# A change to a kernel

A Trainium2 kernel in Tile. Each change is traced through the code before it is run; then its result is given, and at the end why.

## The inputs

From the reference program:

~~~python
D_MODEL = 1024
BATCH = 1
SEQ = 1024
DEPTH = 2
DEC_BATCH = 1
DEC_SEQ = 32
PAST_LEN = 512
CHUNK = 64
N_A_LAYERS = DEPTH // 2
N_B_LAYERS = DEPTH - N_A_LAYERS
D_RNN = 1408
N_RG_BLOCKS = 16
RG_BLOCK = D_RNN // N_RG_BLOCKS
CONV_W = 4
LRU_C = 8.0
N_HEADS = 16
N_KV_HEADS = 4
HEAD_DIM = 64
GROUP = N_HEADS // N_KV_HEADS
WINDOW = 128
WINDOW_CHUNKS = WINDOW // CHUNK
ROPE_THETA = 10000.0
EPS = 1e-6
kernel_name = "yoco_rglru_swa_sink_stream_step"
_drawn_inputs = setup_inputs
def setup_inputs(seed: int = 0) -> dict:
    key = jax.random.key(seed)
    ks = jax.random.split(key, 32)
    f32 = jnp.float32
    nrm = lambda k, shape, s: jax.random.normal(k, shape, f32) * s
    u = jax.random.uniform(ks[20], (N_A_LAYERS, D_RNN), f32, 0.9, 0.999)
    a0 = u ** (1.0 / LRU_C)
    lru_lambda = jnp.log(a0) - jnp.log1p(-a0)
    return {
        "x_prompt": nrm(ks[0], (BATCH, SEQ, D_MODEL), 1.0),
        "x_sample": nrm(ks[1], (DEC_BATCH, DEC_SEQ, D_MODEL), 1.0),
        "state_conv": nrm(ks[2], (N_A_LAYERS, DEC_BATCH, CONV_W - 1, D_RNN), 1.0),
        "state_rnn": nrm(ks[3], (N_A_LAYERS, DEC_BATCH, D_RNN), 0.5),
        "cache_k": nrm(ks[4], (DEC_BATCH, WINDOW, N_KV_HEADS, HEAD_DIM), 1.0),
        "cache_v": nrm(ks[5], (DEC_BATCH, WINDOW, N_KV_HEADS, HEAD_DIM), 1.0),
        "norm_pre_a": 1.0 + nrm(ks[6], (N_A_LAYERS, D_MODEL), 0.02),
        "w_in_a": nrm(ks[7], (N_A_LAYERS, D_MODEL, 2 * D_RNN), D_MODEL ** -0.5),
        "conv_w_a": nrm(ks[8], (N_A_LAYERS, CONV_W, D_RNN), CONV_W ** -0.5),
        "conv_b_a": nrm(ks[9], (N_A_LAYERS, D_RNN), 0.01),
        "w_gate_r": nrm(ks[10], (N_A_LAYERS, N_RG_BLOCKS, RG_BLOCK, RG_BLOCK), RG_BLOCK ** -0.5),
        "b_gate_r": nrm(ks[11], (N_A_LAYERS, D_RNN), 0.01),
        "w_gate_i": nrm(ks[12], (N_A_LAYERS, N_RG_BLOCKS, RG_BLOCK, RG_BLOCK), RG_BLOCK ** -0.5),
        "b_gate_i": nrm(ks[13], (N_A_LAYERS, D_RNN), 0.01),
        "lru_lambda": lru_lambda,
        "w_out_a": nrm(ks[14], (N_A_LAYERS, D_RNN, D_MODEL), D_RNN ** -0.5),
        "norm_post_a": 1.0 + nrm(ks[15], (N_A_LAYERS, D_MODEL), 0.02),
        "norm_kv": 1.0 + nrm(ks[16], (D_MODEL,), 0.02),
        "w_kv": nrm(ks[17], (D_MODEL, 2 * N_KV_HEADS * HEAD_DIM), D_MODEL ** -0.5),
        "norm_pre_b": 1.0 + nrm(ks[18], (N_B_LAYERS, D_MODEL), 0.02),
        "w_in_b": nrm(ks[19], (N_B_LAYERS, D_MODEL, 2 * N_HEADS * HEAD_DIM), D_MODEL ** -0.5),
        "attn_sinks": nrm(ks[21], (N_B_LAYERS, N_HEADS), 0.5),
        "w_out_b": nrm(ks[22], (N_B_LAYERS, N_HEADS * HEAD_DIM, D_MODEL), (N_HEADS * HEAD_DIM) ** -0.5),
        "norm_post_b": 1.0 + nrm(ks[23], (N_B_LAYERS, D_MODEL), 0.02),
    }
def setup_inputs(seed=0):
    import zlib
    import numpy as np
    out = dict(_drawn_inputs(seed))
    spreads = {}
    factors = {'b_gate_r': 8.0,
     'b_gate_i': 8.0,
     'norm_post_a': 3.101,
     'norm_kv': 2.819,
     'norm_pre_b': 3.649,
     'attn_sinks': 64.0,
     'norm_post_b': 17.281}
    for name, (base, spread) in spreads.items():
        noise = np.random.default_rng([zlib.crc32(name.encode()), seed]).standard_normal(out[name].shape)
        drawn = base * np.exp(spread * noise) if base else spread * noise
        out[name] = __import__('jax').numpy.asarray(drawn.astype(out[name].dtype))
    for name, factor in factors.items():
        out[name] = (out[name] * factor).astype(out[name].dtype)
    return out
~~~

## The kernel

This version passes the check below.

~~~python
from contextlib import ExitStack
import numpy as np
import concourse.bass as bass
import concourse.tile as tile
from concourse import mybir
from concourse.masks import make_identity
F32 = mybir.dt.float32
F32R = mybir.dt.float32r
AF = mybir.ActivationFunctionType
ALU = mybir.AluOpType
AX = mybir.AxisListType
PSUM = bass.MemoryType.PSUM
DRAM = bass.MemoryType.DRAM
P = 128
SEQ, DEC = 1024, 32
TOK = SEQ + DEC
GAP = 3
S0 = SEQ + GAP
W = 1062
EPS = 1e-6
NEG = -1e30
KD = 8
MR = 11
NSA = [(0, 384), (384, 768), (768, W)]
NSB = [(0, 384), (384, 768), (768, TOK)]
OUT = [[(0, 384)], [(384, 768), (SEQ, TOK)], [(768, SEQ)]]
YC = [(0, 384), (384, 800)]
NP_A = 12
BLK = 88
def _neighbours(t):
    left, right = (P * t) % BLK, -(P * (t + 1)) % BLK
    out = []
    if t and left:
        out.append((t - 1, P - left, left))
    if t < MR - 1 and right:
        out.append((t + 1, 0, right))
    return out
PACKED, NATIVE = [], []
for _t in range(MR):
    _n = _neighbours(_t)
    _small = _n if sum(n for _, _, n in _n) <= 64 else [min(_n, key=lambda e: e[2])]
    PACKED.append(_small)
    NATIVE.append(next((s for s, _, _ in _n if s not in [e[0] for e in _small]), None))
def width(parts):
    return sum(c1 - c0 for c0, c1 in parts)
def trunk(tc, A):
    with ExitStack() as ctx:
        _trunk(ctx, tc, tc.nc, A)
def _trunk(ctx, tc, nc, A):
    V, S, G = nc.vector, nc.scalar, nc.gpsimd
    def pool(name, side="left", bufs=1, **kw):
        return ctx.enter_context(tc.tile_pool(name=name, bufs=bufs, side=side, **kw))
    cst = pool("cst")
    dram = ctx.enter_context(tc.tile_pool(name="dram", bufs=1, space=DRAM))
    psctx = ExitStack()
    psum = psctx.enter_context(tc.tile_pool(name="psum", bufs=8, space=PSUM))
    ring = pool("ring")
    def urgent(offset=300):
        return tc.high_priority(offset=offset)
    def pin(i, on=True):
        return tc.keep_in_program_order(i) if on else i
    def bank(name, tag="mm", bufs=None):
        return psum.tile([P, 512], F32, tag=tag, name=name, bufs=bufs or nbank)
    nbank = 8
    GAIN_ACT = ('qA0', 'qB0')
    HI_DVE = ('ina13', 'ina14')
    LO_POOL = ('ina3', 'ina4', 'ina5', 'gate0', 'gate1', 'ob0_0', 'ob0_1', 'ob0_2')
    ones = cst.tile([P, P], F32, name="ones")
    V.memset(ones, 1.0 / 1024.0)
    epst = cst.tile([P, 1], F32, name="epst")
    V.memset(epst, EPS)
    warm = cst.tile([P, 1], F32, name="warm")
    S.activation(warm, epst, AF.Tanh)
    gains = cst.tile([P, 5 * KD], F32, name="gains")
    nc.scalar.dma_start(gains, A["gains"])
    pa = cst.tile([P, MR, NP_A], F32, name="pa")
    convst = cst.tile([P, MR, 2, 3], F32, name="convst")
    rnnst = cst.tile([P, MR, 2], F32, name="rnnst")
    hscr = dram.tile([MR, P, W], F32, name="hscr")
    def g_of(which, k):
        return gains[:, which * KD + k:which * KD + k + 1]
    def split(dst_hi, dst_lo, src, lo_eng=None, hi_dve=False):
        if hi_dve:
            V.tensor_copy(dst_hi, src)
        else:
            S.activation(dst_hi, src, AF.Copy)
        (lo_eng or V).tensor_tensor(dst_lo, src, dst_hi.bitcast(F32), op=ALU.subtract)
    def split_scaled(dst_hi, dst_lo, src, gain):
        S.activation(dst_hi, src, AF.Copy, scale=gain)
        V.scalar_tensor_tensor(dst_lo, src, gain, dst_hi.bitcast(F32), op0=ALU.mult, op1=ALU.subtract)
    def weights(src, kn, name, gain=None):
        out = []
        for k0 in range(0, kn, 4):
            kk = min(4, kn - k0)
            raw = ring.tile([P, 4, P], F32, tag="raw", bufs=4, name=f"raw_{name}_{k0}")
            nc.sync.dma_start(raw[:, :kk, :], src[:, k0:k0 + kk, :])
            if gain is not None and name not in GAIN_ACT:
                with urgent():
                    G.tensor_tensor(raw[:, :kk, :], raw[:, :kk, :],
                                    gains[:, gain * KD + k0:gain * KD + k0 + kk].unsqueeze(2).to_broadcast([P, kk, P]),
                                    op=ALU.mult)
            hi = ring.tile([P, 4, P], F32R, tag="whi", bufs=6, name=f"whi_{name}_{k0}")
            lo = ring.tile([P, 4, P], F32R, tag="wlo", bufs=6, name=f"wlo_{name}_{k0}")
            with urgent():
                if name in GAIN_ACT:
                    for i in range(kk):
                        split_scaled(hi[:, i, :], lo[:, i, :], raw[:, i, :], g_of(gain, k0 + i))
                else:
                    split(hi[:, :kk, :], lo[:, :kk, :], raw[:, :kk, :], G if name in LO_POOL else None, name in HI_DVE)
            out += [(hi[:, i, :], lo[:, i, :]) for i in range(kk)]
        return out
    def mm3(ps, ws, xs, last=True):
        n = len(ws)
        for i, ((wh, wl), (xh, xl)) in enumerate(zip(ws, xs)):
            nc.tensor.matmul(ps, wh, xh, start=i == 0, stop=False)
            nc.tensor.matmul(ps, wh, xl, start=False, stop=False)
            nc.tensor.matmul(ps, wl, xh, start=False, stop=last and i == n - 1)
    def rsqrt_of(dst, sq, tmp_pool, nm, n):
        ps = bank(f"ss_{nm}")
        for i, x in enumerate(sq):
            nc.tensor.matmul(ps[:, :n], ones, x, start=i == 0, stop=i == len(sq) - 1)
        y = tmp_pool(f"y_{nm}")
        t = tmp_pool(f"t_{nm}")
        S.activation(y, ps[:, :n], AF.Abs_reciprocal_sqrt, bias=epst, scale=1.0)
        V.scalar_tensor_tensor(t, ps[:, :n], EPS, y, op0=ALU.add, op1=ALU.mult)
        V.scalar_tensor_tensor(t, t, -0.5, y, op0=ALU.mult, op1=ALU.mult)
        V.scalar_tensor_tensor(dst, t, 1.5, y, op0=ALU.add, op1=ALU.mult)
    xctx = ExitStack()
    xpool = xctx.enter_context(tc.tile_pool(name="xpool", bufs=1, side="left"))
    rs = xpool.tile([P, W], F32, name="rs")
    xhi = [xpool.tile([P, W], F32R, name=f"xhi{k}") for k in range(KD)]
    xlo = [xpool.tile([P, W], F32R, name=f"xlo{k}") for k in range(KD)]
    bctx = ExitStack()
    rows = bctx.enter_context(tc.tile_pool(name="rows", bufs=1, side="right"))
    NROW, NS = 24, 3
    def row(name, dt=F32, w=W + 3):
        return rows.tile([P, W + 3], dt, tag="row", bufs=NROW, name=name)[:, :w]
    wts = {}
    def prep_in(m):
        wts[m] = weights(A["w_in_a"][m], KD, f"ina{m}")
    def x_of(c0, c1):
        return [(xhi[k][:, c0:c1], xlo[k][:, c0:c1]) for k in range(KD)]
    conv, chl, ext, gw, pack = {}, {}, {}, {}, {}
    def branch_mm(t, ns=(0, 1, 2)):
        if t not in ext:
            ext[t] = row(f"ext{t}")
            G.memset(ext[t][:, 0:3], 0.0)
        banks = []
        for n in ns:
            c0, c1 = NSA[n]
            ps = bank(f"br{t}_{n}")
            mm3(ps[:, :c1 - c0], wts[t], x_of(c0, c1))
            banks.append((n, ps))
        return banks
    def branch_evac(t, banks):
        for n, ps in banks:
            c0, c1 = NSA[n]
            with urgent():
                V.tensor_tensor(ext[t][:, 3 + c0:3 + c1], ps[:, :c1 - c0], rs[:, c0:c1], op=ALU.mult)
    def branch_conv(t, n=None):
        c0, c1 = (0, W) if n is None else NSA[n]
        e = ext[t]
        if c0 == 0:
            conv[t] = row(f"conv{t}", w=W)
            chl[t] = (row(f"chi{t}", F32R, W), row(f"clo{t}", F32R, W))
        if c1 == W:
            G.tensor_copy(convst[:, t, 0, :], e[:, SEQ:SEQ + 3])
            G.tensor_copy(convst[:, t, 1, :], e[:, S0 + DEC:S0 + DEC + 3])
            G.tensor_copy(e[:, S0:S0 + 3], pa[:, t, 9:12])
            del ext[t]
        c = conv[t][:, c0:c1]
        V.tensor_scalar(c, e[:, c0:c1], pa[:, t, 0:1], pa[:, t, 4:5], op0=ALU.mult, op1=ALU.add)
        for k in (1, 2, 3):
            V.scalar_tensor_tensor(c, e[:, c0 + k:c1 + k], pa[:, t, k:k + 1], c, op0=ALU.mult, op1=ALU.add)
        split(*(x[:, c0:c1] for x in chl[t]), c)
    accs, sqs, nrm, tails = (row(nm) for nm in ("accs", "sqs", "nrm", "tails"))
    wraw = [ring.tile([P, 4, P], F32, tag="raw", bufs=4, name=f"raw_ina0_{k0}") for k0 in (0, 4)]
    def x_load(n, k):
        c0, c1 = NSA[n]
        st = row(f"xst{n}_{k}", w=2 * (c1 - c0)).rearrange("p (k c) -> p k c", k=2)
        nc.sync.dma_start(st, A["xT"][k:k + 2].rearrange("k p c -> p k c")[:, :, c0:c1])
        return st
    def w_split(key, raws):
        wts[key] = []
        for i, raw in enumerate(raws):
            hi = ring.tile([P, 4, P], F32R, tag="whi", bufs=6, name=f"whi_{key}_{i}")
            lo = ring.tile([P, 4, P], F32R, tag="wlo", bufs=6, name=f"wlo_{key}_{i}")
            split(hi, lo, raw)
            wts[key] += [(hi[:, j, :], lo[:, j, :]) for j in range(4)]
    nc.scalar.dma_start(pa, A["pa"])
    nc.sync.dma_start(wraw[0], A["w_in_a"][0][:, 0:4, :])
    stages = {(0, 0): x_load(0, 0)}
    nc.sync.dma_start(wraw[1], A["w_in_a"][0][:, 4:8, :])
    for k in (2, 4, 6):
        stages[0, k] = x_load(0, k)
    w_split(0, wraw)
    def x_split(n):
        c0, c1 = NSA[n]
        for k in range(KD):
            raw = stages[n, k - k % 2][:, k % 2, :]
            split_scaled(xhi[k][:, c0:c1], xlo[k][:, c0:c1], raw, g_of(0, k))
    def x_squares(n):
        (c0, c1), w = NSA[n], NSA[n][1] - NSA[n][0]
        acc, out = accs[:, c0:c1], [accs[:, c0:c1]]
        for k in range(KD):
            raw = stages[n, k - k % 2][:, k % 2, :]
            if k == 0:
                S.activation(acc, raw, AF.Square)
                continue
            sq = sqs[:, k % 2 * 384:k % 2 * 384 + w] if k < KD - 1 else tails[:, c0:c1]
            S.activation(sq, raw, AF.Square)
            if k < KD - 1:
                G.tensor_tensor(acc, acc, sq, op=ALU.add)
            else:
                out.append(sq)
        return out
    def x_norm(n):
        c0, c1 = NSA[n]
        parts = iter(nrm[:, i * 384:i * 384 + c1 - c0] for i in range(2))
        rsqrt_of(rs[:, c0:c1], sums[n], lambda nm: next(parts), f"a{n}", c1 - c0)
        for m in range(NS):
            branch_evac(m, open_[n][m])
        for m in range(NS):
            branch_conv(m, n)
    sums, open_ = {}, {0: [], 1: [], 2: []}
    for n in range(3):
        x_split(n)
        sums[n] = x_squares(n)
        if n < 2:
            for k in range(0, KD, 2):
                stages[n + 1, k] = x_load(n + 1, k)
        if n:
            x_norm(n - 1)
        for m in range(NS):
            if n == 0 and m:
                prep_in(m)
            open_[n].append(branch_mm(m, (n,)))
    x_norm(2)
    sp = rows.tile([P, 6, MR], F32, name="sp")
    lam = pa[:, :, 7]
    e1, e2, e3, e4 = (sp[:, i, :] for i in range(4))
    nsp, psp = sp[:, 4, :], sp[:, 5, :]
    hb = rows.tile([P, 2, MR], F32, name="hb")
    V.tensor_scalar(e1, lam, -1.0, None, op0=ALU.mult)
    V.tensor_tensor(e2, lam, e1, op=ALU.max)
    S.activation(e2, e2, AF.Exp, scale=-1.0)
    V.tensor_scalar(e3, e2, 2.0, None, op0=ALU.add)
    V.reciprocal(e3, e3)
    V.tensor_tensor(e2, e2, e3, op=ALU.mult)
    V.tensor_tensor(e3, e2, e2, op=ALU.mult)
    V.tensor_scalar(e4, e3, 1.0 / 17.0, 1.0 / 15.0, op0=ALU.mult, op1=ALU.add)
    for d in (13.0, 11.0, 9.0, 7.0, 5.0, 3.0, 1.0):
        V.tensor_tensor(e4, e4, e3, op=ALU.mult)
        V.tensor_scalar(e4, e4, 1.0 / d, None, op0=ALU.add)
    V.tensor_tensor(e4, e4, e2, op=ALU.mult)
    V.tensor_scalar(e4, e4, 2.0, None, op0=ALU.mult)
    V.scalar_tensor_tensor(e4, e1, 0.0, e4, op0=ALU.max, op1=ALU.add)
    V.tensor_scalar(nsp, e4, -4.0, None, op0=ALU.mult)
    V.tensor_scalar(psp, e4, 4.0, None, op0=ALU.mult)
    V.tensor_scalar(hb[:, 0, :], pa[:, :, 5], 0.5, None, op0=ALU.mult)
    V.tensor_scalar(hb[:, 1, :], pa[:, :, 6], 0.5, None, op0=ALU.mult)
    def prep_gate(t):
        gw[t] = weights(A["wg"][t], 4 + 2 * (NATIVE[t] is not None), f"gate{t}")
    def pack_rows(t):
        pk = row(f"pack{t}", F32R, W)
        h, off = sum(n for _, _, n in PACKED[t]), 0
        for s_, r0, n in PACKED[t]:
            for x in range(2):
                (nc.sync if x else nc.scalar).dma_start(pk[x * h + off:x * h + off + n, :].bitcast(F32),
                                                       chl[s_][x][r0:r0 + n, :].bitcast(F32))
            off += n
        pack[t] = (pk, 2 * h)
    def gates(t):
        w = gw.pop(t)
        pk, kp = pack.pop(t)
        ri = []
        for g in range(2):
            r = row(f"g{g}_{t}", w=W)
            ri.append(r)
            ws, src = [w[g]], [t]
            if NATIVE[t] is not None:
                ws.append(w[4 + g])
                src.append(NATIVE[t])
            for n, (c0, c1) in enumerate(NSA):
                ps = bank(f"gt{t}_{g}_{n}")[:, :c1 - c0]
                mm3(ps, ws, [(chl[s][0][:, c0:c1], chl[s][1][:, c0:c1]) for s in src], last=False)
                nc.tensor.matmul(ps, w[2 + g][0][:kp], pk[:kp, c0:c1], start=False, stop=False)
                nc.tensor.matmul(ps, w[2 + g][1][:kp], pk[:kp, c0:c1], start=False, stop=True)
                with urgent():
                    S.activation(r[:, c0:c1], ps, AF.Tanh, bias=hb[:, g, t:t + 1], scale=0.5)
        return ri
    def recur_1(t, ri):
        r, i = ri
        a = row(f"a{t}", w=W)
        S.activation(a, r, AF.Exp, bias=nsp[:, t:t + 1], scale=nsp[:, t:t + 1])
        S.activation(r, r, AF.Tanh, bias=psp[:, t:t + 1], scale=psp[:, t:t + 1])
        u = row(f"u{t}", w=W)
        if t in SQ_POOL:
            G.tensor_tensor(u, a, a, op=ALU.mult)
        else:
            S.activation(u, a, AF.Square)
        G.memset(a[:, S0 - 1:S0], 0.0)
        V.scalar_tensor_tensor(u, u, 1.0, r, op0=ALU.add, op1=ALU.mult)
        c = conv.pop(t)
        V.scalar_tensor_tensor(i, i, 1.0, c, op0=ALU.add, op1=ALU.mult)
        half[t] = (a, i, u)
    def recur_2(t):
        a, i, u = half.pop(t)
        pin(S.activation(u, u, AF.Sqrt), t == 8)
        if t < 7:
            S.activation(warm, u[:, 0:1], AF.Tanh)
        V.scalar_tensor_tensor(i, i, 0.5, u, op0=ALU.mult, op1=ALU.mult)
        G.tensor_copy(i[:, S0 - 1:S0], pa[:, t, 8:9])
        h = u
        V.tensor_tensor_scan(h, a, i, 0.0, ALU.mult, ALU.add)
        G.tensor_copy(rnnst[:, t, 0:1], h[:, SEQ - 1:SEQ])
        G.tensor_copy(rnnst[:, t, 1:2], h[:, S0 + DEC - 1:S0 + DEC])
        nc.scalar.dma_start(hscr[t], h)
    half = {}
    SQ_POOL = (7, 8, 9, 10)
    def recur(t, ri):
        recur_1(t, ri)
        for x in (t,) if t < 8 else (8, 9, 10) if t == 10 else ():
            recur_2(x)
    gq = {}
    def gate_mm(m):
        gq[m] = []
        for n, (c0, c1) in enumerate(NSA):
            ps = bank(f"gb{m}_{n}")
            mm3(ps[:, :c1 - c0], wts[MR + m], x_of(c0, c1))
            gq[m].append(ps)
        del wts[MR + m]
    GATES_AT = ((), (), (), (0,), (1,), (2,), (3,), (4,), (5,), (6,), (7,), (8, 9, 10))
    for t in range(MR):
        if t >= NS:
            branch_evac(t, branch_mm(t))
        wts.pop(t)
        if t >= NS - 2:
            prep_in(t + 2)
        with urgent():
            if t >= NS:
                branch_conv(t)
            if t >= 1:
                pack_rows(t - 1)
                prep_gate(t - 1)
        for i in GATES_AT[t]:
            recur(i, gates(i))
    pack_rows(MR - 1)
    prep_gate(MR - 1)
    gate_mm(0)
    prep_in(MR + 2)
    for t in GATES_AT[MR]:
        recur(t, gates(t))
    nc.scalar.dma_start(A["o_conv"], convst)
    nc.scalar.dma_start(A["o_rnn"], rnnst)
    bctx.close()
    units = ctx.enter_context(tc.tile_pool(name="units", bufs=1, side="right", reuse_waits="tile"))
    NU, NV, NN = 44, 18, 3
    def unit(name, dt=F32, w=384):
        return units.tile([P, 416], dt, tag="u", bufs=NU, name=name)[:, :w]
    def norm_tile(name, w):
        return units.tile([P, 416], F32, tag="n", bufs=NN, name=name)[:, :w]
    def part(name, w):
        if w > 288:
            return unit(name, F32R, w)
        return units.tile([P, 288], F32R, tag="v", bufs=NV, name=name)[:, :w]
    yraw, yhl, hs = {}, {}, {}
    LATE = (9, 10)
    def load_h(m):
        for n, (c0, c1) in enumerate(NSA):
            hs[m, n] = unit(f"h{m}_{n}", w=c1 - c0)
            (nc.sync if m else nc.gpsimd).dma_start(hs[m, n], hscr[m][:, c0:c1])
    def gate_post(m):
        for n, (c0, c1) in enumerate(NSA):
            w, wb = c1 - c0, NSB[n][1] - NSB[n][0]
            ps = gq[m][n]
            h = hs.pop((m, n))
            u = unit(f"u{m}_{n}", w=w)
            t = unit(f"t{m}_{n}", w=w)
            V.tensor_tensor(u, ps[:, :w], rs[:, c0:c1], op=ALU.mult)
            S.activation(t, u, AF.Tanh, scale=0.5)
            V.scalar_tensor_tensor(t, t, 1.0, u, op0=ALU.add, op1=ALU.mult)
            y = unit(f"y{m}_{n}", w=wb) if m in LATE else u[:, :wb]
            if n < 2:
                V.scalar_tensor_tensor(y, t, 0.5, h, op0=ALU.mult, op1=ALU.mult)
            else:
                V.scalar_tensor_tensor(y[:, :256], t[:, :256], 0.5, h[:, :256], op0=ALU.mult, op1=ALU.mult)
                V.scalar_tensor_tensor(y[:, 256:], t[:, 256 + GAP:256 + GAP + DEC], 0.5,
                                       h[:, 256 + GAP:256 + GAP + DEC], op0=ALU.mult, op1=ALU.mult)
            if m in LATE:
                yraw[m, n] = y
            else:
                yhl[m, n] = (part(f"yh{m}_{n}", wb), part(f"yl{m}_{n}", wb))
                split(*yhl[m, n], y)
        del gq[m]
    def prep_outa(gi, m):
        wts[f"{gi}_{m}"] = weights(A["w_out_a"][m], MR, f"outa{gi}_{m}")
    load_h(0)
    for m in range(MR):
        if m + 1 < MR:
            load_h(m + 1)
        if m:
            gate_mm(m)
            if m + 2 < MR:
                prep_in(MR + m + 2)
        if m == MR - 2:
            prep_outa(0, 0)
        gate_post(m)
    xctx.close()
    kctx = ExitStack()
    tabs = kctx.enter_context(tc.tile_pool(name="tabs", bufs=1, side="left", reuse_waits="tile"))
    cos, sin = tabs.tile([P, TOK], F32, name="cos"), tabs.tile([P, TOK], F32, name="sin")
    r1 = tabs.tile([P, TOK], F32, name="r1")
    rc = tabs.tile([P, 3, 9], F32, name="rc")
    nc.scalar.dma_start(cos, A["cos"])
    nc.scalar.dma_start(sin, A["sin"])
    kvp = kctx.enter_context(tc.tile_pool(name="kvp", bufs=1, side="left", reuse_waits="tile"))
    lctx = ExitStack()
    late = lctx.enter_context(tc.tile_pool(name="late", bufs=1, side="left", reuse_waits="tile"))
    NT = 12 + 6 * len(LATE)
    for n in range(3):
        for m in LATE:
            w = NSB[n][1] - NSB[n][0]
            hl = [late.tile([P, 384], F32R, tag="t", bufs=NT, name=f"y{x}{m}_{n}")[:, :w] for x in "hl"]
            split(*hl, yraw.pop((m, n)))
            yhl[m, n] = tuple(hl)
    def tmp(name, w=384):
        return late.tile([P, 384], F32, tag="t", bufs=NT, name=name)[:, :w]
    AHEAD = {(1, 0): 1, (1, 1): 3, (1, 2): 0, (4, 0): 0, (4, 1): 0}
    xn = {}
    x1scr = dram.tile([KD, P, TOK], F32, name="x1scr")
    def load_parts(dst, src, parts):
        o = 0
        for c0, c1 in parts:
            nc.sync.dma_start(dst[:, o:o + c1 - c0], src[:, c0:c1])
            o += c1 - c0
    def post_norm(n, zs, acc, gain):
        if gain == 4:
            src, parts = x1scr, OUT[n]
        else:
            src, parts = A["xT"], [NSB[n]] if n < 2 else [(768, SEQ), (S0, S0 + DEC)]
        w = width(parts)
        rest = [unit(f"res{gain}_{n}_{m}", w=w) for m in range(KD)]
        for m, res in enumerate(rest):
            load_parts(res, src[m], parts)
        yield -1
        r = norm_tile(f"r{gain}_{n}", w)
        rsqrt_of(r, acc, lambda nm: norm_tile(nm, w), f"p{gain}_{n}", w)
        yield -1
        ahead = AHEAD[gain, n]
        def scaled(m):
            if m < KD:
                pin(V.tensor_tensor(zs[m], zs[m], r, op=ALU.mult), gain == 4 or n < 2)
        for m in range(ahead):
            scaled(m)
        for m, res in enumerate(rest):
            scaled(m + ahead)
            V.tensor_tensor(zs[m], zs[m], res, op=ALU.add)
            yield m
    def square_sum(sums, z, key, i, w, up=0):
        q = unit(f"q{key}_{i}", w=w)
        with urgent(up):
            S.activation(q, z, AF.Square)
        if i and i not in TERMS.get(key, ()):
            G.tensor_tensor(sums[0], sums[0], q, op=ALU.add)
        else:
            sums.append(q)
    TERMS = {"p1_2": (7,)}
    def norms_a(n, zs, acc):
        c0, c1 = NSB[n]
        w = c1 - c0
        acc1 = []
        for m in post_norm(n, zs, acc, 1):
            if m >= 0:
                xn[m, n] = (part(f"xh{m}_{n}", w), part(f"xl{m}_{n}", w))
                split(*xn[m, n], zs[m])
                nc.scalar.dma_start(x1scr[m][:, c0:c1], zs[m])
                square_sum(acc1, zs[m], f"x1_{n}", m, w)
            yield
        rsqrt_of(r1[:, c0:c1], acc1, lambda nm: norm_tile(nm, w), f"x1_{n}", w)
        for tab in (cos, sin):
            G.tensor_tensor(tab[:, c0:c1], tab[:, c0:c1], r1[:, c0:c1], op=ALU.mult)
        ps = bank(f"rc{n}")
        for i, t0 in enumerate(range(c0, c1, P)):
            m = min(P, c1 - t0)
            for j, x in enumerate(acc1):
                nc.tensor.matmul(ps[:m, i:i + 1], x[:, t0 - c0:t0 - c0 + m], ones[:, 0:1],
                                 start=j == 0, stop=j == len(acc1) - 1)
        k = (w + P - 1) // P
        full = w // P
        for m, lo_, hi_ in ((P, 0, full), (w % P, full, k)):
            if hi_ > lo_:
                y, t, v = (rc[:m, i, 3 * n + lo_:3 * n + hi_] for i in range(3))
                src = ps[:m, lo_:hi_]
                S.activation(y, src, AF.Abs_reciprocal_sqrt, bias=epst[:m], scale=1.0)
                V.scalar_tensor_tensor(t, src, EPS, y, op0=ALU.add, op1=ALU.mult)
                V.scalar_tensor_tensor(t, t, -0.5, y, op0=ALU.mult, op1=ALU.mult)
                V.scalar_tensor_tensor(v, t, 1.5, y, op0=ALU.add, op1=ALU.mult)
    def pump(steps):
        for i in steps:
            next(na[int(i)], None)
    NORM_AT = ("01", "0000", "0000", "1111", "1111", "", "", "")
    NORM_KV = (("0", "2" * 10), ("1", ""), ("2", ""))
    korder = [k for k in range(MR) if k not in LATE] + list(LATE)
    REUSE = 2
    orders = (list(range(KD)), [m for m in range(KD - 1, KD - 1 - REUSE, -1)] + list(range(KD - REUSE)))
    for gi, (grp, order) in enumerate(zip(((0, 1), (2,)), orders)):
        zs = {n: {} for n in grp}
        acc = {}
        for i, m in enumerate(order):
            if i + 1 < KD and f"{gi}_{order[i + 1]}" not in wts:
                prep_outa(gi, order[i + 1])
            ws = wts[f"{gi}_{m}"]
            if gi == 0 and m >= KD - REUSE:
                wts[f"1_{m}"] = ws
            for n in grp:
                w = NSB[n][1] - NSB[n][0]
                ps = bank(f"oa{m}_{n}")[:, :w]
                mm3(ps, [ws[k] for k in korder], [yhl[k, n] for k in korder])
                z = tmp(f"z{m}_{n}") if gi == 0 else late.tile([P, 288], F32, tag="z", bufs=KD, name=f"z{m}_{n}")
                with urgent(600):
                    S.activation(z, ps, AF.Copy, scale=g_of(1, m))
                zs[n][m] = z
                square_sum(acc.setdefault(n, []), ps, f"p1_{n}", i, w, 600)
            if gi == 1:
                pump(NORM_AT[i])
        if gi == 0:
            na = [norms_a(n, zs[n], acc[n]) for n in grp]
            pump("01")
        else:
            na.append(norms_a(2, zs[2], acc[2]))
    kscr = dram.tile([4, P, 1280], F32, name="kscr")
    vscr = dram.tile([10, P, 512], F32, name="vscr")
    qscr = dram.tile([4, 4, P, TOK], F32, name="qscr")
    ogscr = dram.tile([6, P, TOK], F32, name="ogscr")
    def att_tile(name, shape, dt, tag, bufs):
        return att.tile([P] + shape, dt, tag=tag, bufs=bufs, name=name)
    def kv_tile(name, shape, dt, tag, bufs=1):
        return kvp.tile([P] + shape, dt, tag=tag, bufs=bufs, name=name)
    def quad(name):
        return kv_tile(name, [4, 384], F32R, "quad")
    def x1_of(c0, c1):
        n = next(i for i in range(3) if NSB[i][0] <= c0 < NSB[i][1])
        o = NSB[n][0]
        return [(xn[k, n][0][:, c0 - o:c1 - o], xn[k, n][1][:, c0 - o:c1 - o]) for k in range(KD)]
    def mm3_steps(ps, ws, xs, every=6):
        n, c = len(ws), 0
        for i, ((wh, wl), (xh, xl)) in enumerate(zip(ws, xs)):
            for l, r in ((wh, xh), (wh, xl), (wl, xh)):
                nc.tensor.matmul(ps, l, r, start=c == 0, stop=c == 3 * n - 1)
                c += 1
                if c % every == 0 and c < 3 * n:
                    yield
    def rope(n, wA, wB, nm, norm=None):
        c0, c1 = NSB[n]
        w = c1 - c0
        pa_, pb_ = bank(f"rA{nm}")[:, :w], bank(f"rB{nm}")[:, :w]
        yield from mm3_steps(pa_, wA, x1_of(c0, c1))
        yield
        yield from mm3_steps(pb_, wB, x1_of(c0, c1))
        if norm is not None:
            norm()
        t = [unit(f"rp{i}{nm}", w=w) for i in range(4)]
        for i, (p, tab) in enumerate(((pa_, cos), (pb_, sin), (pb_, cos), (pa_, sin))):
            V.tensor_tensor(t[i], p, tab[:, c0:c1], op=ALU.mult)
        G.tensor_tensor(t[0], t[0], t[1], op=ALU.subtract)
        G.tensor_tensor(t[2], t[2], t[3], op=ALU.add)
        rope_out[nm] = (t[0], t[2])
        yield
    rope_out = {}
    def run(gen):
        for _ in gen:
            pass
    def halves(nm, a, b, w):
        q = quad(f"quad{nm}")
        for i, x in enumerate((a, b)):
            split(q[:, i, :w], q[:, 2 + i, :w], x)
        return q
    def k_block(n, wA, wB, norm):
        nm = f"k{n}"
        c0, c1 = NSB[n]
        run(rope(n, wA, wB, nm, norm))
        a, b = rope_out.pop(nm)
        q = halves(nm, a, b, c1 - c0)
        dst = kscr.rearrange("x p c -> p x c")
        if n < 2:
            nc.sync.dma_start(dst[:, :, c0:c1], q.bitcast(F32))
        else:
            nc.sync.dma_start(dst[:, :, c0:SEQ], q[:, :, :256].bitcast(F32))
            nc.sync.dma_start(dst[:, :, 1152:1184], q[:, :, 256:256 + DEC].bitcast(F32))
            for i, x in enumerate((a, b)):
                nc.sync.dma_start(A["o_k"][i], x[:, 128:256 + DEC])
    def prep_m(key, src, kn, gain):
        wts[key] = weights(src, kn, f"{key}", gain=gain)
    def prep_v():
        out = []
        for i in range(4):
            raw = ring.tile([P, 2, 256], F32, tag="raw", bufs=4, name=f"raw_v{i}")
            nc.sync.dma_start(raw, A["wv"][:, 2 * i:2 * i + 2, :])
            for j in range(2):
                hl = [late.tile([P, 384], F32R, tag="t", bufs=NT, name=f"w{x}_v{i}_{j}")[:, :256] for x in "hl"]
                split_scaled(*hl, raw[:, j, :], g_of(2, 2 * i + j))
                out.append(tuple(hl))
        return out
    def v_pack(nm, src, m, r=None):
        v = kv_tile(f"v{nm}", [4, 2, 64], F32R, "vpk", 2)
        s4 = src.rearrange("p (g d) -> p g d", g=4)
        if r is None:
            split(v[:m, :, 0, :], v[:m, :, 1, :], s4)
        else:
            S.activation(v[:m, :, 0, :], s4, AF.Copy, scale=r)
            V.scalar_tensor_tensor(v[:m, :, 1, :], s4, r, v[:m, :, 0, :].bitcast(F32), op0=ALU.mult, op1=ALU.subtract)
        return v
    def v_block(t, wv):
        m = P if t < 8 else DEC
        ps = bank(f"v{t}")[:m, :256]
        xs = x1_of(t * P, t * P + m)
        for k in range(KD):
            (wh, wl), (xh, xl) = wv[k], xs[k]
            nc.tensor.matmul(ps, xh, wh, start=k == 0, stop=False)
            nc.tensor.matmul(ps, xl, wh, start=False, stop=False)
            nc.tensor.matmul(ps, xh, wl, start=False, stop=k == KD - 1)
        r = rc[:m, 2, t:t + 1]
        v = v_pack(t, ps, m, r)
        nc.sync.dma_start(vscr[t if t < 8 else 9][:m], v[:m].rearrange("p g x d -> p (g x d)").bitcast(F32))
        if t >= 7:
            f = unit(f"vf{t}")
            S.activation(f[:m, :256], ps, AF.Copy, scale=r)
            nc.sync.dma_start(A["o_v"][(t - 7) * P:(t - 7) * P + m], f[:m, :256])
    prep_m("kA", A["w_k"][0], KD, 2)
    prep_m("kB", A["w_k"][1], KD, 2)
    ck = unit("ck")
    nc.scalar.dma_start(ck[:, :256], A["ck"])
    cq = halves("ck", ck[:, :128], ck[:, 128:256], 128)
    nc.scalar.dma_start(kscr.rearrange("x p c -> p x c")[:, :, SEQ:SEQ + 128], cq[:, :, :128].bitcast(F32))
    cv = unit("cv")
    nc.scalar.dma_start(cv[:, :256], A["cv"])
    cvp = v_pack("c", cv[:, :256], P)
    nc.sync.dma_start(vscr[8], cvp.rearrange("p g x d -> p (g x d)").bitcast(F32))
    zero = kv_tile("zero", [512], F32, "oh")
    G.memset(zero, 0.0)
    nc.sync.dma_start(vscr[9][DEC:], zero[:P - DEC])
    nc.scalar.dma_start(kscr.rearrange("x p c -> p x c")[:, :, 1184:1280],
                        zero[:, :384].rearrange("p (x c) -> p x c", x=4))
    ident = cst.tile([P, P], F32, name="ident")
    make_identity(nc, ident)
    mask = kv_tile("mask", [256], F32, "mask")
    V.memset(mask, 0.0)
    V.memset(mask[:64, 192:], NEG)
    V.memset(mask[64:, :64], NEG)
    smask = kv_tile("smask", [256], F32, "smask")
    V.memset(smask, 0.0)
    V.memset(smask[:, 160:], NEG)
    snk = kv_tile("snk", [20], F32, "snk")
    nsnk = kv_tile("nsnk", [20], F32, "nsnk")
    nc.scalar.dma_start(snk, A["snk"])
    V.tensor_scalar(nsnk, snk, -1.0, None, op0=ALU.mult)
    wv = prep_v()
    for n in range(3):
        k_block(n, wts["kA"], wts["kB"], lambda: pump(NORM_KV[n][0]))
        for t in range(3 * n, 3 * n + 3):
            v_block(t, wv)
        pump(NORM_KV[n][1])
    del wts["kA"], wts["kB"]
    psctx.close()
    psum = ctx.enter_context(tc.tile_pool(name="psum_b", bufs=3, space=PSUM, reuse_waits="tile"))
    nbank = 3
    lctx.close()
    actx = ExitStack()
    att = actx.enter_context(tc.tile_pool(name="att", bufs=1, side="left", reuse_waits="tile"))
    QU, KU, VU, SG, TT = {}, {}, {}, {}, {}
    def q_block(g, n):
        nm = f"q{g}_{n}"
        c0, c1 = NSB[n]
        w = c1 - c0
        yield from rope(n, wts[f"qA{g}"], wts[f"qB{g}"], nm)
        a, b = rope_out.pop(nm)
        q = halves(nm, a, b, w)
        nc.sync.dma_start(qscr[g].rearrange("x p c -> p x c")[:, :, c0:c1], q[:, :, :w].bitcast(F32))
        QU[g, n] = att_tile(f"Q{g}_{n}", [4, 384], F32R, "Q", 3)
        if n == 2:
            QS[g] = att_tile(f"QS{g}", [4, DEC], F32R, "QS", 2)
        for x in range(4):
            nc.sync.dma_start(QU[g, n][32 * x:32 * x + 32, :, :w].bitcast(F32),
                              qscr[g, x].rearrange("(h d) c -> d h c", h=4)[:, :, c0:c1])
            if n == 2:
                nc.sync.dma_start(QS[g][32 * x:32 * x + 32].bitcast(F32),
                                  qscr[g, x].rearrange("(h d) c -> d h c", h=4)[:, :, SEQ:])
    ON_ACT = (2, 3)
    OG_AT = ((0, 1, 2), (3, 4, 5), ())
    PER, NORM_B = (6, 6, 6, 7), (2, 1, 1, 2, 2, 2, 0, 0)
    KB0 = (0, 256, 640)
    KB1 = (384, 768, 1280)
    def load_kv(g, n):
        KU[g, n] = att_tile(f"K{g}_{n}", [2, 640], F32R, "K", 2)
        VU[g, n] = att_tile(f"V{g}_{n}", [5, 128], F32R, "V", 2)
        w = KB1[n] - KB0[n]
        for dup in range(2):
            for half in range(2):
                p0 = dup * 64 + half * 32
                nc.sync.dma_start(KU[g, n][p0:p0 + 32, :, :w].bitcast(F32),
                                    kscr.rearrange("(l f) p c -> p l f c", l=2)[32 * g:32 * g + 32, :, half, KB0[n]:KB1[n]])
        t0, t1 = KB0[n] // P, KB1[n] // P
        nc.sync.dma_start(VU[g, n][:, :t1 - t0, :].bitcast(F32),
                            vscr.rearrange("t p c -> p t c")[:, t0:t1, g * 128:g * 128 + 128])
    def gate_block(m, n):
        c0, c1 = NSB[n]
        w = c1 - c0
        ps = bank(f"gB{m}_{n}")[:, :w]
        yield from mm3_steps(ps, wts[f"g{m}"], x1_of(c0, c1))
        t, u = unit(f"sg{m}_{n}", w=w), unit(f"su{m}_{n}", w=w)
        with urgent():
            V.tensor_tensor(u, ps, r1[:, c0:c1], op=ALU.mult)
        S.activation(t, u, AF.Tanh, scale=0.5)
        V.scalar_tensor_tensor(t, t, 1.0, u, op0=ALU.add, op1=ALU.mult)
        SG[m, n] = t
        yield
    QS = {}
    def stage_s(g, j):
        smp = j == 8
        n = 2 if smp else j // 3
        if (g, n) not in KU:
            load_kv(g, n)
        nm = f"{g}_{j}"
        nh, nk = (1 if smp else 4), (1 if j == 0 else 2)
        t0 = 3 if smp else max(j - 1, 0) - KB0[n] // P
        w = nk * P
        ks = slice(t0 * P, t0 * P + 256)
        sm = att_tile(f"sm{nm}", [4, 4], F32, "sm", 4)
        nmax, d, rsum, rl = (sm[:, i, :nh] for i in range(4))
        sk = slice(16 + g, 17 + g) if smp else slice(4 * g, 4 * g + 4)
        msk = smask if smp else mask[:, 256 - w:]
        pt = att_tile(f"P{nm}", [4, 256], F32, "P", 2)
        for h0 in range(0, nh, 2):
            sb = bank(f"S{nm}_{h0}", "S", 2)
            for h in range(h0, min(h0 + 2, nh)):
                q = QS[g].rearrange("p h c -> p (h c)") if smp else QU[g, n][:, h, P * j - NSB[n][0]:P * j - NSB[n][0] + P]
                s = sb[:, (h - h0) * 256:(h - h0) * 256 + 256]
                for hl in range(2):
                    nc.tensor.matmul(s, q, KU[g, n][:, hl, ks], start=hl == 0, stop=hl == 1)
            for h in range(h0, min(h0 + 2, nh)):
                V.tensor_tensor_reduce(pt[:, h, :w], sb[:, (h - h0) * 256:(h - h0) * 256 + w], msk,
                                       -0.125, nsnk[:, sk][:, h:h + 1], op0=ALU.add, op1=ALU.min,
                                       accum_out=nmax[:, h:h + 1])
                S.activation(pt[:, h, :w], pt[:, h, :w], AF.Exp, bias=nmax[:, h:h + 1], scale=-1.0,
                             accum_out=rsum[:, h:h + 1])
        V.tensor_tensor(d, snk[:, sk], nmax, op=ALU.add)
        S.activation(d, d, AF.Exp)
        V.tensor_tensor(rsum, rsum, d, op=ALU.add)
        V.reciprocal(rl, rsum)
        for h in range(nh):
            if h in ON_ACT:
                S.activation(pt[:, h, :w], pt[:, h, :w], AF.Copy, scale=rl[:, h:h + 1])
            else:
                V.tensor_scalar(pt[:, h, :w], pt[:, h, :w], rl[:, h:h + 1], None, op0=ALU.mult)
        return dict(P=pt, nh=nh, nk=nk, t0=t0, n=n, nm=nm, smp=smp)
    def stage_t(st):
        nm, w = st["nm"], st["nh"] * P
        st["p"] = []
        for kt in range(st["nk"]):
            tb = bank(f"T{nm}_{kt}", "T", 2)[:, :w]
            for h in range(st["nh"]):
                nc.tensor.transpose(tb[:, h * P:(h + 1) * P], st["P"][:, h, kt * P:(kt + 1) * P], ident)
            hl = [att_tile(f"p{x}{nm}_{kt}", [512], F32R, "p" + x, 2)[:, :w] for x in "hl"]
            split(*hl, tb)
            st["p"].append(hl)
    def stage_o(g, j, st):
        n, w, nk = st["n"], st["nh"] * P, st["nk"]
        ob = bank(f"O{st['nm']}", "O", 1)[:, :w]
        for kt in range(nk):
            for i, x in enumerate(st["p"][kt]):
                nc.tensor.matmul(ob, VU[g, n][:, st["t0"] + kt, :], x, start=kt + i == 0, stop=kt == nk - 1 and i == 1)
        half = kv_tile(f"oh{st['nm']}", [512], F32, "oh")
        S.activation(half[:64, :w], ob[64:128], AF.Copy)
        q = w // 4
        c0 = 256 if st["smp"] else P * j - NSB[n][0]
        if (g, n) not in TT:
            TT[g, n] = [unit(f"T{g}_{n}_{i}", w=NSB[n][1] - NSB[n][0]) for i in range(2)]
        for h in range(4):
            V.tensor_tensor(TT[g, n][h // 2][64 * (h % 2):64 * (h % 2) + 64, c0:c0 + q],
                            ob[:64, h * q:(h + 1) * q], half[:64, h * q:(h + 1) * q], op=ALU.add)
    ogl = {}
    def finish_og(g, n):
        for i in range(2):
            t, m = TT[g, n][i], 2 * g + i
            V.scalar_tensor_tensor(t, t, 0.5, SG.pop((m, n)), op0=ALU.mult, op1=ALU.mult)
            if g < 3:
                nc.scalar.dma_start(ogscr[m][:, NSB[n][0]:NSB[n][1]], t)
            else:
                ogl[m, n] = t
        del TT[g, n]
    for nm, mi in (("qA0", 0), ("qB0", 1)):
        prep_m(nm, A["w_in_b"][mi], KD, 3)
    for n in range(3):
        run(q_block(0, n))
    def fillers(g):
        for m in (2 * g, 2 * g + 1):
            prep_m(f"g{m}", A["w_in_b"][8 + m], KD, 3)
        for n in range(3):
            for m in (2 * g, 2 * g + 1):
                yield from gate_block(m, n)
            if g == 3:
                for m in OG_AT[n]:
                    load_og(m, 0)
        for m in (2 * g, 2 * g + 1):
            del wts[f"g{m}"]
        if g < 3:
            for x, nm in enumerate("AB"):
                prep_m(f"q{nm}{g + 1}", A["w_in_b"][2 * (g + 1) + x], KD, 3)
            for n in range(3):
                yield from q_block(g + 1, n)
        else:
            yield from out_b(0)
    oghl, zb, accb = {}, {}, {}
    def load_og(m, n):
        w = width(OUT[n])
        oghl[m, n] = (part(f"ogh{m}_{n}", w), part(f"ogl{m}_{n}", w))
        if m < 6:
            raw = unit(f"ogr{m}_{n}", w=w)
            load_parts(raw, ogscr[m], OUT[n])
            split(*oghl[m, n], raw)
            return
        o = 0
        for c0, c1 in OUT[n]:
            i = min(c0 // 384, 2)
            split(*(x[:, o:o + c1 - c0] for x in oghl[m, n]), ogl[m, i][:, c0 - NSB[i][0]:c1 - NSB[i][0]])
            o += c1 - c0
    def prep_outb(n, m):
        if m < KD:
            prep_m(f"ob{n}_{m}", A["w_out_b"][m], KD, None)
    def out_b(n):
        w = width(OUT[n])
        prep_outb(n, 0)
        for m in range(KD):
            if (m, n) not in oghl:
                load_og(m, n)
        zb[n] = []
        accb[n] = []
        for m in range(KD):
            prep_outb(n, m + 1)
            ps = bank(f"obm{m}_{n}")[:, :w]
            yield from mm3_steps(ps, wts.pop(f"ob{n}_{m}"), [oghl[k, n] for k in range(KD)])
            z = unit(f"zb{m}_{n}", w=w)
            square_sum(accb[n], ps, f"p4_{n}", m, w)
            S.activation(z, ps, AF.Copy, scale=g_of(4, m))
            zb[n].append(z)
            if m < 6:
                load_og(m, n + 1)
            if n == 1:
                for k in T_AT[m]:
                    prep_t(k // KD, k % KD)
            yield m
    def norm_b(n):
        for m in post_norm(n, zb[n], accb[n], 4):
            if m >= 0:
                nc.sync.dma_start(A["o_y"][m][:, YC[n][0]:YC[n][1]], zb[n][m])
            yield
    for g in range(4):
        fil = fillers(g)
        per = PER[g]
        todo = [0, 1, 2]
        st = {0: stage_s(g, 0)}
        for j in range(9):
            if j < 8:
                st[j + 1] = stage_s(g, j + 1)
            stage_t(st[j])
            for _ in range(per):
                next(fil, None)
            stage_o(g, j, st.pop(j))
            while todo and j >= (2, 5, 8)[todo[0]] and (2 * g + 1, todo[0]) in SG:
                finish_og(g, todo.pop(0))
        if g == 3:
            break
        run(fil)
        for n in todo:
            finish_og(g, n)
    run(fil)
    for n in todo:
        finish_og(3, n)
    actx.close()
    kctx.close()
    fin = ctx.enter_context(tc.tile_pool(name="fin", bufs=1, side="left", reuse_waits="tile"))
    T_AT = ((), (), (), (0, 1), (2, 3), (4, 5), (6, 7), (14, 15))
    wt = {}
    def fin_tile(name, w, tag, dt=F32, bufs=1):
        return fin.tile([P, w], dt, tag=tag, bufs=bufs, name=name)[:, :w]
    def prep_t(c, k):
        raw = ring.tile([P, 4, P], F32, tag="raw", bufs=4, name=f"raw_t{c}_{k}").rearrange("p a b -> p (a b)")
        nc.sync.dma_start(raw, A["w_out_t"][c, k])
        if c and k < 6:
            wt[c, k] = tuple(ring.tile([P, 4, P], F32R, tag=f"w{x}", bufs=6, name=f"wt{x}{c}_{k}").rearrange("p a b -> p (a b)")
                             for x in ("hi", "lo"))
        else:
            wt[c, k] = tuple(fin_tile(f"wt{x}{c}_{k}", 512, "wt" + x, F32R, 10) for x in "hl")
        split(*wt[c, k], raw)
    def out_t():
        gpost = fin_tile("gpost", 1024, "gpost", bufs=1)
        nc.sync.dma_start(gpost, A["gpost"])
        x1t = fin.tile([P, KD, 256], F32, name="x1t")
        nc.sync.dma_start(x1t, x1scr.rearrange("m p c -> p m c")[:, :, 768:SEQ])
        sm = fin.tile([P, 2, 8], F32, name="smt")
        for m in range(KD):
            if (m, 2) not in oghl:
                load_og(m, 2)
        for k in range(6):
            prep_t(1, k)
        zt = [fin_tile(f"zt{t}", 1024, "zt", bufs=2) for t in range(2)]
        xt = {}
        def residual(t):
            for c in range(2):
                xt[t, c] = bank(f"xt{t}_{c}", "ST"[t], 2)
                for i in range(4):
                    nc.tensor.transpose(xt[t, c][:, i * P:(i + 1) * P], x1t[:, 4 * c + i, t * P:(t + 1) * P], ident)
        for c in range(2):
            for t in range(2):
                ps = bank(f"ot{t}_{c}")
                yield from mm3_steps(ps, [tuple(x[:, t * P:(t + 1) * P] for x in oghl[k, 2]) for k in range(KD)],
                                     [wt[c, k] for k in range(KD)])
                junk = fin_tile(f"junk{t}_{c}", 512, "junk", bufs=1)
                s0, s1, ms, y, r = (sm[:, t, i:i + 1] for i in range(5))
                S.activation(junk, ps, AF.Square, accum_out=s1 if c else s0)
                if c == 0:
                    V.tensor_scalar(s0, s0, 1.0 / 1024.0, EPS, op0=ALU.mult, op1=ALU.add)
                V.tensor_tensor(zt[t][:, c * 512:(c + 1) * 512], ps, gpost[:, c * 512:(c + 1) * 512], op=ALU.mult)
                if c == 1:
                    residual(t)
                    S.activation(y, s1, AF.Abs_reciprocal_sqrt, bias=s0, scale=1.0 / 1024.0)
                    V.tensor_scalar(ms, s1, 1.0 / 1024.0, s0, op0=ALU.mult, op1=ALU.add)
                    V.tensor_scalar(ms, ms, y, y, op0=ALU.mult, op1=ALU.mult)
                    V.tensor_scalar(ms, ms, -0.5, 1.5, op0=ALU.mult, op1=ALU.add)
                    V.tensor_tensor(r, ms, y, op=ALU.mult)
                    for i in range(2):
                        z = zt[t][:, i * 512:(i + 1) * 512]
                        V.scalar_tensor_tensor(z, z, r, xt[t, i], op0=ALU.mult, op1=ALU.add)
                        (nc.scalar if i else nc.sync).dma_start(A["o_yt"][t][:, i * 512:(i + 1) * 512], z)
                yield
    nb = norm_b(0)
    for m in out_b(1):
        if m is not None:
            for _ in range(NORM_B[m]):
                next(nb, None)
    run(nb)
    nb = norm_b(1)
    next(nb)
    for _ in out_t():
        next(nb, None)
    run(nb)
def layout(i):
    f = np.float32
    xp, xs = i["x_prompt"][0], i["x_sample"][0]
    xT = np.zeros((KD, P, W), f)
    xT[:, :, :SEQ] = xp.T.reshape(KD, P, SEQ)
    xT[:, :, S0:S0 + DEC] = xs.T.reshape(KD, P, DEC)
    def mtiles(w):
        k, m = w.shape
        return np.ascontiguousarray(w.reshape(k // P, P, m // P, P).transpose(2, 1, 0, 3))
    def chan(v):
        return v.reshape(-1, P).T
    out = {"xT": xT, "w_in_a": mtiles(i["w_in_a"][0])}
    out["gains"] = np.ascontiguousarray(np.concatenate(
        [chan(v) for v in (i["norm_pre_a"][0], i["norm_post_a"][0], i["norm_kv"], i["norm_pre_b"][0], i["norm_post_b"][0])], axis=1))
    cols = [i["conv_w_a"][0][k] for k in range(4)] + [i["conv_b_a"][0], i["b_gate_r"][0], i["b_gate_i"][0],
            i["lru_lambda"][0], i["state_rnn"][0, 0]] + [i["state_conv"][0, 0, k] for k in range(3)]
    out["pa"] = np.ascontiguousarray(np.stack([chan(v) for v in cols], axis=2))
    wg = np.zeros((MR, P, 3, 2, P), f)
    for g, name in enumerate(("w_gate_r", "w_gate_i")):
        full = np.zeros((MR * P, MR * P), f)
        for b in range(16):
            full[b * BLK:b * BLK + BLK, b * BLK:b * BLK + BLK] = i[name][0, b]
        for t in range(MR):
            cols = slice(t * P, t * P + P)
            wg[t, :, 0, g] = full[cols, cols]
            rows_ = np.concatenate([full[s * P + r0:s * P + r0 + n, cols] for s, r0, n in PACKED[t]])
            wg[t, :2 * len(rows_), 1, g] = np.concatenate([rows_, rows_])
            if NATIVE[t] is not None:
                wg[t, :, 2, g] = full[NATIVE[t] * P:NATIVE[t] * P + P, cols]
    out["wg"] = wg.reshape(MR, P, 6, P)
    out["w_out_a"] = mtiles(i["w_out_a"][0])
    kvw = 256
    kcol = np.arange(kvw).reshape(4, 2, 32).transpose(1, 0, 2).reshape(-1)
    qcol = np.arange(1024).reshape(4, 4, 2, 32).transpose(0, 2, 1, 3).reshape(-1)
    out["w_k"] = mtiles(i["w_kv"][:, :kvw][:, kcol])
    out["wv"] = np.ascontiguousarray(i["w_kv"][:, kvw:].reshape(KD, P, 256).transpose(1, 0, 2))
    out["w_out_b"] = mtiles(i["w_out_b"][0])
    out["w_out_t"] = np.ascontiguousarray(i["w_out_b"][0].reshape(KD, P, 2, 512).transpose(2, 0, 1, 3))
    out["gpost"] = np.ascontiguousarray(np.broadcast_to(i["norm_post_b"][0], (P, 1024)))
    wb = i["w_in_b"][0]
    out["w_in_b"] = mtiles(np.concatenate([wb[:, :1024][:, qcol], wb[:, 1024:]], axis=1))
    out["ck"] = np.ascontiguousarray(i["cache_k"][0].reshape(128, 4, 2, 32).transpose(1, 3, 2, 0).reshape(P, 256))
    out["cv"] = np.ascontiguousarray(i["cache_v"][0].reshape(128, 256))
    sk = i["attn_sinks"][0]
    out["snk"] = np.ascontiguousarray(np.concatenate(
        [np.repeat(sk.reshape(16, 1), P, axis=1).T, np.repeat(sk.reshape(4, 4), 32, axis=1).T], axis=1))
    inv = np.float32(10000.0) ** (-np.arange(32, dtype=f) / np.float32(32))
    pos = np.concatenate([np.arange(SEQ), 512 + np.arange(DEC)]).astype(f)
    ang = (pos[:, None] * inv[None, :].astype(f)).astype(f)
    out["cos"] = np.ascontiguousarray(np.tile(np.cos(ang.astype(np.float64)).astype(f).T, (4, 1)))
    out["sin"] = np.ascontiguousarray(np.tile(np.sin(ang.astype(np.float64)).astype(f).T, (4, 1)))
    return out
_OUTS = {"o_y": (KD, P, 800), "o_yt": (2, P, 1024), "o_conv": (P, MR, 2, 3), "o_rnn": (P, MR, 2), "o_k": (2, P, 160), "o_v": (160, 256)}
def kernel(**inputs):
    import concourse.bacc as bacc
    from concourse.bass_utils import run_bass_kernel_spmd
    arrays = layout({k: np.asarray(v) for k, v in inputs.items()})
    nc = bacc.Bacc("TRN2", target_bir_lowering=False, num_devices=1)
    A = {k: nc.dram_tensor(k, a.shape, mybir.dt.from_np(a.dtype), kind="ExternalInput").ap() for k, a in arrays.items()}
    for k, shape in _OUTS.items():
        A[k] = nc.dram_tensor(k, shape, F32, kind="ExternalOutput").ap()
    with tile.TileContext(nc, schedule_with_timeline_sim=True) as tc:
        trunk(tc, A)
    r = run_bass_kernel_spmd(nc, [arrays], core_ids=[0]).results[0]
    y = r["o_y"].reshape(KD * P, 800).T
    y = np.concatenate([y[:768], r["o_yt"].reshape(256, 1024), y[768:]])
    conv = r["o_conv"].transpose(2, 3, 1, 0).reshape(2, 3, MR * P)
    rnn = r["o_rnn"].transpose(2, 1, 0).reshape(2, MR * P)
    k = np.ascontiguousarray(r["o_k"].reshape(2, 4, 32, 160).transpose(3, 1, 0, 2)).reshape(160, 4, 64)
    v = r["o_v"].reshape(160, 4, 64)
    c = np.ascontiguousarray
    return (y[None, :SEQ], y[None, SEQ:], c(conv[0])[None, None], c(rnn[0])[None, None], c(k[:P])[None], c(v[:P])[None],
            c(conv[1])[None, None], c(rnn[1])[None, None], c(k[P:])[None], c(v[P:])[None])
~~~

## The check

Each version is built for the chip and then run in the instruction-level simulator with its race detector on. The run must end, and the outputs must be finite and agree with the reference within bounds. A version can fail by a data race, a semaphore race, a deadlock, NaN or inf, wrong values, a read of memory that it has not written, or a refusal by the build. The simulator fills memory that was never written with NaN and refuses most reads of bytes that still belong to an earlier tile. Tile gives a tile its slot at its first write; tiles of one tag take their slots in the order in which the code first writes them, while other ready work may be reordered; a deadlock over slots is found when the kernel is built.

## Change 1, to the kernel above

~~~diff
--- before.py
+++ after.py
@@ -315,7 +315,7 @@
         V.tensor_tensor_scan(h, a, i, 0.0, ALU.mult, ALU.add)
         G.tensor_copy(rnnst[:, t, 0:1], h[:, SEQ - 1:SEQ])
         G.tensor_copy(rnnst[:, t, 1:2], h[:, S0 + DEC - 1:S0 + DEC])
-        nc.scalar.dma_start(hscr[t], h)
+        nc.sync.dma_start(hscr[t], h)
     half = {}
     SQ_POOL = (7, 8, 9, 10)
     def recur(t, ri):
@@ -370,15 +370,22 @@
         for n, (c0, c1) in enumerate(NSA):
             hs[m, n] = unit(f"h{m}_{n}", w=c1 - c0)
             (nc.sync if m else nc.gpsimd).dma_start(hs[m, n], hscr[m][:, c0:c1])
+    gut = {}
+    def gate_evac(m, ns=(0, 1, 2)):
+        for n in ns:
+            c0, c1 = NSA[n]
+            w = c1 - c0
+            gut[m, n] = u, t = unit(f"u{m}_{n}", w=w), unit(f"t{m}_{n}", w=w)
+            with urgent():
+                V.tensor_tensor(u, gq[m][n][:, :w], rs[:, c0:c1], op=ALU.mult)
+            S.activation(t, u, AF.Tanh, scale=0.5)
     def gate_post(m):
-        for n, (c0, c1) in enumerate(NSA):
-            w, wb = c1 - c0, NSB[n][1] - NSB[n][0]
-            ps = gq[m][n]
+        for n in range(3):
+            wb = NSB[n][1] - NSB[n][0]
+            if (m, n) not in gut:
+                gate_evac(m, (n,))
+            u, t = gut.pop((m, n))
             h = hs.pop((m, n))
-            u = unit(f"u{m}_{n}", w=w)
-            t = unit(f"t{m}_{n}", w=w)
-            V.tensor_tensor(u, ps[:, :w], rs[:, c0:c1], op=ALU.mult)
-            S.activation(t, u, AF.Tanh, scale=0.5)
             V.scalar_tensor_tensor(t, t, 1.0, u, op0=ALU.add, op1=ALU.mult)
             y = unit(f"y{m}_{n}", w=wb) if m in LATE else u[:, :wb]
             if n < 2:
@@ -395,6 +402,7 @@
         del gq[m]
     def prep_outa(gi, m):
         wts[f"{gi}_{m}"] = weights(A["w_out_a"][m], MR, f"outa{gi}_{m}")
+    LAG = 5
     load_h(0)
     for m in range(MR):
         if m + 1 < MR:
@@ -405,7 +413,10 @@
                 prep_in(MR + m + 2)
         if m == MR - 2:
             prep_outa(0, 0)
-        gate_post(m)
+        if m < LAG:
+            gate_evac(m)
+        for i in range(max(0, m - 1), m) if m < LAG else (m - 1, m) if m == LAG else (m,):
+            gate_post(i)
     xctx.close()
     kctx = ExitStack()
     tabs = kctx.enter_context(tc.tile_pool(name="tabs", bufs=1, side="left", reuse_waits="tile"))
~~~

### Trace

1. Hunks in order.
   - (a) `recur_2`: the store of `h` to `hscr[t]` moves from the scalar DMA queue to the sync queue.
   - (b) `gate_evac` and dict `gut` are new. They write `u` and `t` (pool `units`, tag "u", 44 slots), reading `gq` banks (tag "mm", 8 banks) and `rs`. The evacuation sits under `urgent()`.
   - (c) `gate_post` loses those lines and takes `u, t` from `gut`, or calls `gate_evac(m, (n,))`.
   - (d) `LAG = 5`.
   - (e) The loop calls `gate_evac(m)` for m < 5 and posts m-1. At m = 5 it posts 4 and 5, and after that it posts m.

2. Loop indices.
   - m = 0: evac(0), then `range(0, 0)` is empty.
   - m = 1: evac(1), `range(0, 1)` posts 0.
   - m = 4: evac(4), post 3.
   - m = 5: no evac call, posts (4, 5). Post 4 finds `gut[4, n]`; post 5 does not and evacuates per n.
   - m = 6 to 10: (m,).

   Every m from 0 to 10 is posted exactly once, so `xctx.close()` still follows every reader of `rs`.

3. Names and shapes. `gut[m, n] = u, t = unit(...), unit(...)` binds one tuple to the key and unpacks it to `u, t`. `gate_post` no longer defines `c0`, `c1`, `w` or `ps`. Its remaining lines use `wb`, `u`, `t`, `h`, `y` and `n` only. Widths from NSA are 384, 384, 294, and `wb` is 384, 384, 288. For n = 2, `t[:, 256 + GAP:256 + GAP + DEC]` reads columns 259 to 290 of 294, all written by the Tanh. `y[:, :256]` and `y[:, 256:]` fill 288 columns. No undefined name and no unwritten column.

4. Does a `gq` entry vanish before its evacuation? `del gq[m]` stays at the end of `gate_post(m)`. `gate_mm(m)` runs before `gate_evac(m)` in the same trip, and `gate_mm(0)` runs before the loop. For m = 1 the order is gate_mm(1), evac(1), post(0), `del gq[0]`. Every read of `gq[m][n]` comes before its deletion.

5. PSUM banks. Each `gate_mm` takes three of eight. Their only readers are the three V multiplies in `gate_evac`, which the code reaches no later relative to `gate_mm(m+1)` than before: evac(m) comes in trip m. At m = 5, post 4 precedes evac(5), but post 4 uses no bank. TensorE write against VectorE read of one bank is a dependency on the same tile, which Tile orders.

6. Does holding `u, t` longer exhaust tag "u"? Each non-late m keeps `yh`, `yl` for n = 0 and 1 in tag "u" (w = 384 > 288), that is 4 slots. The n = 2 parts go to tag "v", two per m, 9 × 2 = 18 = NV.
   - Trip m = 1: h0, h1, h2 = 9; u, t of 0 and 1 = 12; yh, yl growing to 4. At most 25.
   - Trip m = 4: kept parts of m 0 to 2 = 12, h3 to h5 = 9, u, t of 3 and 4 = 12, giving 33, plus 4 while posting 3: 37 at most.
   - Trip m = 5: kept 16, h4 to h6 = 9, u4, t4 = 6: 31. Posting 4 adds 4: 35, before counting releases. Posting 5 then starts from kept 20 + h5, h6 = 26, and u, t and parts for three n add at most 10.

   All stay under 44.

7. The tight end. At m = 9 the kept parts of m 0 to 8 are 36, h9 and h10 are 6, total 42, and u, t make 44. Where does `y9_0` go, a 45th? For a late m, `y` is a separate tile, so the last reader of `u` is `V.scalar_tensor_tensor(t, t, 1.0, u, ...)`, which precedes the write of `y`. The slot of `u` is released and `y9_0` takes it. Afterwards h9_0 and t9_0 fall free: 36 + 2 + 3 + 1 = 42, and the next n again reaches 44. At m = 10: 36 + 3 y9 + 3 h10 = 42, the same pattern. This closes only if u, t of one n are written at a time here. `if (m, n) not in gut: gate_evac(m, (n,))` does that, since m ≥ 5 never pre-evacuates. Had the lag reached m = 9, six early tiles would not fit; LAG = 5 keeps it away.

8. Does `urgent()` on `u` create a cycle? First writes in one tag follow code order, so a raised `u` cannot overtake an earlier `h` load or part. For `u_m` (m in 1 to 4) the earlier tiles are h up to m+1 and the parts of m-2. None needs `gate_mm(m)` or its banks. No backward edge.

9. In-place reuse of `u` as `y`. ScalarE's Tanh and VectorE's add-multiply read `u`; then `y` overwrites it on VectorE, needing `t`, which came from both. `split` reads `y` afterwards. Tile tracks these accesses per tile, and the tuple in `gut` holds views of the same tiles, so tracking persists through the delay.

10. The moved store. `nc.sync.dma_start(hscr[t], h)` is a plain fp32 SBUF-to-DRAM copy, legal on that queue. The Trainium skill's DMA page says two DMAs through one engine or queue are not ordered for read-after-write, so queue position gives no cover to `load_h(m)` for m ≥ 1, now on the same queue. Cover comes from `hscr` being a pool tile: Tile records the write and the later read of `hscr[m]` and emits a completion wait. For m = 0 the gpsimd load depends across queues in the same manner.

11. Can the store block the sync queue into a cycle? The store for t depends on `gates(t)`, whose weights and packed rows are issued earlier in code. A later load may sit behind the store, costing time, but `h` of t needs no load that code places after it. For t = 8, 9, 10 all three stores come after gates(10) and its loads. The scheduler places an instruction after those it waits on, so one queue merges into that order without a loop.

12. Row slots. `h` is `u{t}`, tag "row"; its release now waits on the sync DMA. Slot order and count (24) are unchanged, and rows close before `units` opens. The pinned Sqrt at t = 8 is ScalarE work; the removed ACT-queue DMA was a consumer of `h`, not something the pin relied on for data.

13. Weighing. No step leaves a fault. The riskiest new access is the delayed use of `u, t` across trips against 44 slots. It is closed by `if m < LAG`, which limits the overlap to the start, with 37 slots at most. The second risk, `hscr` written and read on one queue, is closed by Tile's tracking of the DRAM tile. Arithmetic and operands are the same as before. Forecast: the version passes.

Verdict before the run: it passes the check (chance of passing: 90 in 100).

### Result

The version passed the check. It also gave the right result on a Trainium2 chip.

## Why change 1 passed

A near version deadlocked:

~~~text
DeadlockException: Deadlock detected!
Tile t9_1_3569 (needed by I-3571, InstActivation from kernel.py::380) is waiting for a slot of tag 'u' of pool 'units' (bufs=44); all of that tag's slots are held by h10_0_3465, h10_1_3467, h10_2_3469, h9_0_3341, h9_1_3343, h9_2_3345, t9_0_3565, u9_1_3568, yh0_0_2561, yh0_1_2567, yh1_0_2685, yh1_1_2691, yh2_0_2809, yh2_1_2815, yh3_0_2933, yh3_1_2939, yh4_0_3057, yh4_1_3063, yh5_0_3076, yh5_1_3082, yh6_0_3200, yh6_1_3206, yh7_0_3324, yh7_1_3330, yh8_0_3448, yh8_1_3454, yl0_0_2562, yl0_1_2568, yl1_0_2686, yl1_1_2692, yl2_0_2810, yl2_1_2816, yl3_0_2934, yl3_1_2940, yl4_0_3058, yl4_1_3064, yl5_0_3 [cut]
[cut]
~~~

From that version to this one (the hunks that bear on the fault; one other is left out):

~~~diff
--- before.py
+++ after.py
@@ -372,6 +372,7 @@
             (nc.sync if m else nc.gpsimd).dma_start(hs[m, n], hscr[m][:, c0:c1])
     gut = {}
-    def gate_evac(m):
-        for n, (c0, c1) in enumerate(NSA):
+    def gate_evac(m, ns=(0, 1, 2)):
+        for n in ns:
+            c0, c1 = NSA[n]
             w = c1 - c0
             gut[m, n] = u, t = unit(f"u{m}_{n}", w=w), unit(f"t{m}_{n}", w=w)
@@ -379,8 +380,9 @@
                 V.tensor_tensor(u, gq[m][n][:, :w], rs[:, c0:c1], op=ALU.mult)
             S.activation(t, u, AF.Tanh, scale=0.5)
-        del gq[m]
     def gate_post(m):
-        for n, (c0, c1) in enumerate(NSA):
+        for n in range(3):
             wb = NSB[n][1] - NSB[n][0]
+            if (m, n) not in gut:
+                gate_evac(m, (n,))
             u, t = gut.pop((m, n))
             h = hs.pop((m, n))
@@ -411,6 +414,7 @@
         if m == MR - 2:
             prep_outa(0, 0)
-        gate_evac(m)
-        for i in GATED_AT[m]:
+        if m < LAG:
+            gate_evac(m)
+        for i in range(max(0, m - 1), m) if m < LAG else (m - 1, m) if m == LAG else (m,):
             gate_post(i)
     xctx.close()
~~~

Parts `yh`, `yl` of m = 0 to 8 (n = 0, 1) hold 36, and h9 and h10 hold 6. That is 42; `u9_0` and `t9_0` make 44.

The near version called `gate_evac(m)` for all three n before any post. Its message lists 36 parts (the end is cut; 36 follows from the code), six h tiles, `t9_0` and `u9_1`. `u9_0` is absent: its last reader, `V.scalar_tensor_tensor(t, t, 1.0, u, ...)`, needs no slot, and `u9_1` has likely taken its place. `t9_1`, first written by the Tanh (`InstActivation`), then needs a slot. `t9_0` and `h9_0` are released only after `y9_0` is written, but `y9_0` is a separate tile because 9 is in `LATE`, and it stands behind `t9_1` in the tag's order. That is the cycle.

Here `if m < LAG` keeps m = 9 from early evacuation, and `if (m, n) not in gut: gate_evac(m, (n,))` emits `u`, `t`, `y` per n. `y9_0` takes the slot of `u9_0`; `h9_0` and `t9_0` then free two for `u9_1` and `t9_1`.

The rule, first writes in code order within a tag, comes from the stated check; the counts come from the code.

The trace in hindsight. Step 7 decided it: 42 held, 44 with one pair, and the order within each n. The near version's message confirms its warning that the pairs must be written one n at a time.

Recounted as right: 25, 37, 35 and 26 + 10 slots in step 6; 42 at m = 9 and m = 10 in step 7; widths 294 and 288 in step 3.

Step 3 is false in "use `wb`, `u`, `t`, `h`, `y` and `n` only": the lines also read `m`, `LATE`, `yraw` and `yhl`, all defined, so nothing changes. Step 8's list of earlier tiles is incomplete: the `u` and `t` of the trip before and of the earlier n also stand ahead in tag "u", and those of the earlier n do need banks of `gate_mm(m)`; that matmul comes earlier in the code, so no cycle follows.

Steps 5 ("frees in code order") and 11 ("The scheduler places") rested on unseen builder behaviour. The build and simulator pass settle the slot and queue doubts for this version; the chip run also gave the right result.

To carry over. When a change batches the first writes of tiles in a nearly full tag, count the held slots at the fullest trip and check that no tile whose write would free a slot stands behind the waiting tile in that tag's order.
